# A change to a kernel

A Trainium2 kernel in raw Bass. Each change is traced through the code before it is run; then its result is given, and at the end why.

## The inputs

From the reference program:

~~~python
D_MODEL = 1024
BATCH = 1
SEQ = 256
DEPTH = 1
A_HEADS = 4
A_HEAD_DIM = 128
A_WIDTH = A_HEADS * A_HEAD_DIM
A_CHUNK = 128
B_WIDTH = 512
B_KERNEL = 31
C_HEADS = 8
C_NOPE = 64
C_ROPE = 32
C_QK_DIM = C_NOPE + C_ROPE
C_VDIM = 64
C_Q_RANK = 384
C_KV_RANK = 256
Q_BLOCK = 128
ROPE_THETA = 10000.0
N_BRANCHES = 3
N_EXPERTS = 16
EXPERT_FF = 1536
CAPACITY_FACTOR = 2
EPS = 1e-6
IN_SIZES = (
    A_WIDTH,
    A_WIDTH,
    A_WIDTH,
    A_WIDTH,
    4 * A_HEADS,
    2 * B_WIDTH,
    C_Q_RANK,
    C_KV_RANK,
    C_ROPE,
    N_BRANCHES * D_MODEL,
)
IN_WIDTH = int(sum(IN_SIZES))
IN_OFFSETS = tuple(int(o) for o in np.cumsum(IN_SIZES)[:-1])
GDN_HEADS = 4
GDN_DK = 128
GDN_DV = 128
HG_HEADS = 4
HG_DK = 128
HG_DV = 128
GDN_QK = GDN_HEADS * GDN_DK
GDN_V = GDN_HEADS * GDN_DV
HG_K = HG_HEADS * HG_DK
HG_V = HG_HEADS * HG_DV
D_MIX = GDN_V + HG_V
D_IN = 2 * GDN_QK + 2 * GDN_V + 2 * GDN_HEADS + 2 * HG_K + 2 * HG_V
CONV_K = 4
CHUNK = 64
N_EXPERTS_2 = 64
TOP_K = 8
def setup_inputs(seed=0):
    out = dict(first_inputs(seed))
    for name, value in second_inputs(seed + 1).items():
        if name != "x":
            out[name + "_2"] = value
    return out
def setup_inputs(seed=0):
    import zlib
    import numpy as np
    out = dict(_drawn_inputs(seed))
    spreads = {}
    factors = {'conv_ln_b': 8.355,
     'cq_norm_g': 6.627,
     'ckv_norm_g': 3.955,
     'q_norm_g': 7.836,
     'k_norm_g': 4.671,
     'norm1_w_2': 3.488,
     'gdn_norm_w_2': 23.901,
     'hg_lb_2': 4.297,
     'hg_norm_w_2': 21.193,
     'final_norm_w_2': 8.706,
     'a_norm_g': 7.57,
     'conv_b': 5.151,
     'conv_ln_g': 8.0,
     'ffn_norm_g': 5.501,
     'norm2_w_2': 7.29,
     'router_bias_2': 5.324}
    for name, (base, spread) in spreads.items():
        noise = np.random.default_rng([zlib.crc32(name.encode()), seed]).standard_normal(out[name].shape)
        drawn = base * np.exp(spread * noise) if base else spread * noise
        out[name] = __import__('jax').numpy.asarray(drawn.astype(out[name].dtype))
    for name, factor in factors.items():
        out[name] = (out[name] * factor).astype(out[name].dtype)
    return out
~~~

## The kernel

This version passes the check below. Parts that the changes do not touch are left out, as marked.

~~~python
from contextlib import ExitStack
import numpy as np
import concourse.bass as bass
from concourse import mybir
from concourse.alu_op_type import AluOpType as ALU
F32 = mybir.dt.float32
F32R = mybir.dt.float32r
ACT = mybir.ActivationFunctionType
AX = mybir.AxisListType
P = 128
S = 256
TT = S // P
D = 1024
KD = D // P
# ... lines 15 to 20 stand in the diff
CQR, CKR = 384, 256
# ... lines 22 to 50 left out
N_PIECES = 43 + 24 + 18 * E1 + 21 + 3
# ... lines 52 to 64 left out
def build(nc, x_in, stream_in, experts_in, vec_in, cst_in, finw_in, out, order, e1_groups=E1 // 4):
    ctx = ExitStack()
    with ctx:
# ... lines 68 to 70 left out
        def sem(name):
            if name not in sems:
                sems[name] = ctx.enter_context(nc.semaphore(name))
            return sems[name]
# ... lines 75 to 78 left out
        ring, ring_r = zip(*(twice(f"piece{i}", PC) for i in range(SLOTS)))
        x_t = sb("x_t", TT * D).ap().rearrange("p (t d) -> p t d", t=TT)
        xn_t = sb("xn_t", TT * D).ap().rearrange("p (t d) -> p t d", t=TT)
        xnT = sb("xnT", KD * S).ap().rearrange("p (k s) -> p k s", k=KD)
# ... lines 83 to 86 left out
        WORK = 16420
        work, work_r = (v.ap() for v in twice("work", WORK))
        bank = [ctx.enter_context(nc.psum_tensor(f"bank{i}", [P, 512], F32)).ap() for i in range(8)]
# ... lines 90 to 95 left out
        ident, ones, tri = C("ident"), C("ones"), C("tri")
        def cols(base, at, *dims):
            n = int(np.prod(dims))
            v = base[:, at:at + n]
            if len(dims) == 2:
                v = v.rearrange("p (a b) -> p a b", a=dims[0])
            if len(dims) == 3:
                v = v.rearrange("p (a b c) -> p a b c", a=dims[0], b=dims[1])
            if len(dims) == 4:
                v = v.rearrange("p (a b c d) -> p a b c d", a=dims[0], b=dims[1], c=dims[2])
            return v
        def spread(v, n):
            return v.unsqueeze(2).to_broadcast([v.shape[0], v.shape[1], n])
        def repeated(v, n):
            return v.unsqueeze(1).to_broadcast([v.shape[0], n, v.shape[1]])
        modc, cact = small[:, 192:240], small[:, 240:248]
        diagonal = cols(sb("diagonal", 2 * P).ap(), 0, 2, P)
# ... lines 113 to 120 left out
        def full(name):
            return products[name][1:]
        def was_emptied(name):
            return bank_emptied[products[name][0]], turns[name]
        def emptied(name):
            return bank_emptied[products[name][0]]
        def held(name):
            return bank[products[name][0]]
        class Steps:
            def __init__(self, eng, s):
                self.eng, self.s, self.n = eng, s, 0
            def mark(self, ins):
                ins.then_inc(self.s, 1)
                self.n += 1
                return self.n
            def settle(self, n=None):
                self.eng.wait_ge(self.s, self.n if n is None else n)
            def link(self, ins):
                self.mark(ins)
                self.settle()
        landed = [sem(f"landed{i}") for i in range(SLOTS)]
        piece_used = sem("piece_used")
# ... lines 143 to 148 left out
        w0 = 0
        cT = cols(work, w0, 5, S)
        hT = cols(work, w0, 4, S)
# ... lines 152 to 155 left out
        v_ext = cols(work, w0, TT, AH, AD + 1)
# ... lines 157 to 163 stand in the diff
        qk_t = cols(work, w0, TT, 2 * CH, CQK)
# ... lines 165 to 169 left out
        qkT = cols(work, w0, 2 * CH, S)
# ... lines 171 to 175 left out
        rows = {r: work[0:64, w0 + S * i:w0 + S * (i + 1)] for i, r in enumerate((0, 1, 3, 4, 5))}
# ... lines 177 to 186 stand in the diff
        smax, ssum, den = small[:, 128:144], small[:, 144:160], small[:, 160:162]
        w0 = 0
# ... lines 189 to 212 left out
        w0 = 0
# ... lines 214 to 238 left out
        w0 = 2 * TT * D
# ... lines 240 to 287 left out
        def _(pe):
# ... lines 289 to 296 stand in the diff
                    products[name] = (products[name][0], piece_used, len(order))
            def fill(name, readers=1):
                b = len(products) % 8
                products[name] = (b, bank_full[b], None)
                if to_empty[b]:
                    pe.wait_ge(bank_emptied[b], to_empty[b])
                to_empty[b] += readers
                turns[name] = to_empty[b]
                return bank[b]
# ... lines 306 to 310 left out
            def turn(name, blocks, readers=1):
                ps = fill(name, readers)
                for i, (src, n) in enumerate(blocks):
                    m = src.shape[1]
                    last = pe.transpose(ps[0:m, i * n:(i + 1) * n], src, ident[0:n, 0:n])
                complete(last, name)
# ... lines 317 to 324 left out
            def feature_major(name, blocks=2):
                w = cols(piece(name), 0, KD, S)
                ps = fill(name)
                for b in range(blocks):
                    for k in range(KD):
# ... lines 330 to 346 stand in the diff
                    for hk in range(2):
# ... lines 348 to 350 left out
            def project(name, src):
                outs = [(t, n, fill(f"{name}{t}{n}")) for t in range(TT) for n in range(2)]
                for q in range(4):
                    w = cols(piece(f"{name}{q}"), 0, 2, 1024)
                    for t, n, ps in outs:
                        for kk in range(2):
                            k = 2 * q + kk
                            last = pe.matmul(ps, src[:, k, t * P:(t + 1) * P],
                                             w[:, kk, n * 512:(n + 1) * 512],
                                             start=(k == 0), stop=(k == KD - 1))
# ... lines 361 to 370 stand in the diff
                for kb in range(TT):
                    last = pe.matmul(ps[r:r + 64, 0:S], vc_t[:, kb, h, :], probT[h % 2][:, kb, :],
                                     start=(kb == 0), stop=(kb == TT - 1))
                if h % 2:
                    complete(last, f"o{h // 2}")
            def memory(h):
# ... lines 377 to 379 left out
                for d in range(2):
                    ps = fill(f"mem{h}{d}")
                    for t in range(TT):
                        for n, (c, kt) in enumerate(parts[d][t]):
                            last = pe.matmul(ps[:, t * (AD + 1):(t + 1) * (AD + 1)], w[:, c:c + P],
                                             v_ext[:, kt, h, :], start=(n == 0),
# ... lines 386 to 401 stand in the diff
            ps = fill("gates_a")
            for half in range(2):
                for k in range(KD):
                    last = pe.matmul(ps[0:64, half * S:(half + 1) * S],
                                     w[:, k, half * 64:half * 64 + 64], xnT[:, k, :],
                                     start=(k == 0), stop=(k == KD - 1))
# ... lines 408 to 419 stand in the diff
                turn(f"ckvT{t}", [(c_t[:, t, CQR + i * P:CQR + (i + 1) * P], P) for i in range(2)])
# ... lines 421 to 439 left out
            ps = fill("conv_sum")
# ... lines 441 to 457 stand in the diff
                for t in range(TT):
# ... lines 459 to 468 stand in the diff
            for i, r in enumerate((2, 4)):
# ... lines 470 to 473 left out
            for h in range(AH):
# ... lines 475 to 481 left out
                for t in range(TT):
                    last = pe.matmul(ps[:, t * S:(t + 1) * S], fqk[:, 2 * h + 1, t * P:(t + 1) * P],
# ... lines 484 to 505 stand in the diff
# ... lines 506 to 516 left out
            pe.wait_ge(sem("merged_ready"), 4)
# ... lines 518 to 542 left out
            def drain_banks():
# ... lines 544 to 551 stand in the diff
# ... lines 552 to 611 left out
            if e1_groups > 1:
                with pe.Fori(0, e1_groups - 1) as it:
# ... lines 614 to 620 stand in the diff
            for half in range(2):
                for k in range(KD):
                    last = pe.matmul(ps[0:32, half * S:(half + 1) * S], w[:, k, half * 32:half * 32 + 32],
                                     xnT[:, k, :], start=(k == 0), stop=(k == KD - 1))
# ... lines 625 to 632 stand in the diff
# ... lines 633 to 642 left out
                for half in range(2):
# ... lines 644 to 647 left out
# ... lines 648 to 655 stand in the diff
# ... lines 656 to 679 left out
            for i in range(4):
                ps = fill(f"l2{i}")
                for b in range(2):
# ... lines 683 to 689 stand in the diff
# ... lines 690 to 702 left out
            for n in range(1, LEVELS):
# ... lines 704 to 723 left out
                for half in range(2):
                    ps = fill(f"XU{n}{half}")
                    for i in range(4 * half, 4 * half + 4):
                        last = pe.matmul(ps[:, (i % 4) * P:(i % 4 + 1) * P], Xi[:, i, :], Ui[:, i, :],
# ... lines 728 to 734 stand in the diff
# ... lines 735 to 747 left out
# ... lines 748 to 754 stand in the diff
                    turn(f"oo{t}{half}", [(o_t[:, t, (4 * half + i) * P:(4 * half + i + 1) * P], P)
# ... lines 756 to 773 left out
# ... lines 774 to 781 stand in the diff
# ... lines 782 to 924 left out
        def _(act):
# ... lines 926 to 931 left out
            def square_sums(n, updates=0):
                for t in range(TT):
                    if updates:
                        act.wait_ge(sem("x_updated"), TT * (updates - 1) + t + 1)
                    steps.mark(act.activation(xn_t[:, t, :], x_t[:, t, :], ACT.Square,
# ... lines 937 to 942 stand in the diff
            act.activation(cact, V("c"), ACT.Sigmoid).then_inc(sem("c_sig"), 1)
            for j in range(4):
                act.wait_ge(*full(f"F{j + 1}"))
                act.activation(sig_u[:, j, :], held(f"F{j + 1}")[:, S:2 * S],
                               ACT.Sigmoid).then_inc(sem("glu_gate"), 1)
# ... lines 948 to 952 left out
            for i in range(3):
                act.wait_ge(*was_emptied(f"lat{i}"))
# ... lines 955 to 959 left out
            for h in range(AH):
# ... lines 961 to 966 stand in the diff
                    ins = act.activation(v_ext[:, t, 2 * i:2 * i + 2, 0:AD],
                                         cols(held(f"vo{i}"), t * S, 2, AD), ACT.Copy)
                ins.then_inc(emptied(f"vo{i}"), 1)
            for i in range(2):
                act.wait_ge(*full(f"vo{i + 2}"))
                act.activation(so_t[:, :, S * i:S * (i + 1)], cols(held(f"vo{i + 2}"), 0, TT, S),
                               ACT.Sigmoid).then_inc(emptied(f"vo{i + 2}"), 1)
# ... lines 974 to 977 left out
            for t in range(TT):
                for i, (a, b) in enumerate(((0, CQR), (CQR, CQR + CKR))):
                    n = steps.mark(act.activation(c_t[:, t, a:b], c_t[:, t, a:b], ACT.Copy,
# ... lines 981 to 986 stand in the diff
            for half in range(2):
                for t in range(TT):
                    act.wait_ge(*full(f"uq{t}{half}"))
                    act.activation(qk_t[:, t, 4 * half:4 * half + 4, :],
                                   cols(held(f"uq{t}{half}"), 0, 4, CQK),
                                   ACT.Copy).then_inc(emptied(f"uq{t}{half}"), 1)
# ... lines 993 to 996 left out
            for t in range(TT):
                for half in range(2):
# ... lines 999 to 1002 left out
                    act.activation(vc_t[:, t, 4 * half:4 * half + 4, :], kv[:, :, CN:CN + CV],
                                   ACT.Copy).then_inc(emptied(f"ukv{t}{half}"), 1)
            steps.settle()
            for half in range(2):
                for t in range(TT):
                    act.wait_ge(*was_emptied(f"uq{t}{half}"))
# ... lines 1009 to 1014 stand in the diff
            steps.link(act.activation(usq[:, 0, :], held("conv_var")[:, 0:S], ACT.Ln, scale=1.0 / BW,
                                      bias=C("eps")))
# ... lines 1017 to 1032 stand in the diff
                    act.wait_ge(*full(f"o{h // 2 - 1}"))
# ... lines 1034 to 1042 left out
            for h in range(CH):
# ... lines 1044 to 1051 left out
                act.nop().then_inc(emptied(f"sc{h}"), 1)
# ... lines 1053 to 1083 stand in the diff
            act.activation(aff, aff, ACT.Exp).then_inc(sem("affinity_exp"), 1)
            act.wait_ge(sem("x_normed"), 2)
            act.activation(xn_high, xn_t, ACT.Copy).then_inc(sem("xn_high_ready"), 1)
# ... lines 1087 to 1161 left out
            for i in range(2):
                act.wait_ge(*was_emptied(f"S{i + 1}"))
            act.nop().then_inc(sem("gates_by_act"), 1)
            act.preload_act_table_set("silu_and_others")
# ... lines 1166 to 1171 stand in the diff
                    ins = act.activation(iB[:, 4 * t + 2 * i:4 * t + 2 * i + 2, :],
                                         cols(held(f"U{i}"), t * S, 2, P), ACT.Copy)
                ins.then_inc(emptied(f"U{i}"), 1)
# ... lines 1175 to 1185 left out
            for n in range(1, 9):
                act.wait_ge(sem("level_args"), n)
                act.activation(hE, hE, ACT.Exp).then_inc(sem("level_exps"), 1)
                if n <= 6:
                    name = f"S{n + 4}"
                    act.wait_ge(*full(name))
                    act.activation(pad2[:, 2 * (n - 1):2 * n, CONV2 - 1:], cols(held(name), 0, 2, S),
# ... lines 1193 to 1198 stand in the diff
                act.activation(z_gate[:, :, S * i:S * (i + 1)], cols(held(f"U{i + 2}"), 0, TT, S),
# ... lines 1200 to 1336 left out
        def _(dve):
# ... lines 1338 to 1351 left out
            def read_turned(name, gain):
                for t in range(TT):
                    for hk in range(2):
                        dve.wait_ge(*full(f"{name}{t}{hk}"))
                        steps.link(tt(xnT[:, 4 * hk:4 * hk + 4, t * P:(t + 1) * P],
                                      cols(held(f"{name}{t}{hk}"), 0, 4, P),
# ... lines 1358 to 1373 stand in the diff
            tt(cact, cact, V("c"), ALU.mult).then_inc(sem("c_ready"), 1)
# ... lines 1375 to 1443 left out
            dve.nop().then_inc(sem("heads_roped"), 1)
# ... lines 1445 to 1448 left out
# ... lines 1449 to 1455 stand in the diff
# ... lines 1456 to 1459 left out
            for h in range(CH + 1):
# ... lines 1461 to 1466 left out
                if h:
                    g = h - 1
                    dve.wait_ge(sem("probs_summed"), g + 1)
# ... lines 1470 to 1477 stand in the diff
                for d in range(2):
# ... lines 1479 to 1503 left out
            for h in range(AH + 1):
                if h < AH:
# ... lines 1506 to 1523 left out
# ... lines 1524 to 1530 stand in the diff
# ... lines 1531 to 1538 left out
            for i in range(2):
                dve.wait_ge(*was_emptied(f"vo{i + 2}"))
# ... lines 1541 to 1547 stand in the diff
                dve.wait_ge(*full(f"memT{t}"))
                steps.link(tt(hT[:, :, t * P:(t + 1) * P], cols(held(f"memT{t}"), 0, 4, P),
# ... lines 1550 to 1572 stand in the diff
# ... lines 1573 to 1648 left out
            def read_modulated(name, weight, shift, scale):
                steps.link(stt(scol1, scale, 1.0, weight, ALU.add, ALU.mult))
                dve.nop().then_inc(sem("scales_ready"), 1)
                for t in range(TT):
# ... lines 1653 to 1657 left out
                    tt(out_, out_, spread(shift[:, 0:4], P), ALU.add).then_inc(sem("xnT_ready"), 1)
# ... lines 1659 to 1661 left out
# ... lines 1662 to 1670 stand in the diff
            ts(oml, lb, -1.0, 1.0, ALU.mult, ALU.add).then_inc(sem("oml_ready"), 1)
            dve.wait_ge(*was_emptied("rows2"))
# ... lines 1673 to 1777 left out
# ... lines 1778 to 1784 stand in the diff
# ... lines 1785 to 1823 left out
# ... lines 1824 to 1830 stand in the diff
# ... lines 1831 to 1837 left out
            for i in range(4):
# ... lines 1839 to 1845 stand in the diff
# ... lines 1846 to 2006 left out
            for t in range(TT):
                dve.wait_ge(sem("rstd_ready"), 4 + t + 1)
                stt(xn_t[:, t, :], x_t[:, t, :], rstd[:, t:t + 1], finw, ALU.mult,
# ... lines 2010 to 2015 stand in the diff
                pool.wait_ge(piece_used, it * 72 + max(first1 + 6 + 18 * (j - 2), first1 + 12 if j == 2 else 1))
# ... lines 2017 to 2030 left out
            for j in range(1, 4):
# ... lines 2032 to 2037 stand in the diff
                        pool.wait_ge(sem("U_ready"), 2)
                    else:
                        pool.wait_ge(*full(f"X{n - 1}{i}"))
# ... lines 2041 to 2045 left out
            nc.gpsimd.tensor_tensor(x_low, xn_t, x_high, ALU.subtract).then_inc(sem("x_low_ready"), 1)
        @block.sync
        def _(sp):
            sp.dma_start(x_t, x_in.rearrange("o (t p) d -> p (o t) d", p=P)).then_inc(inputs_landed, 16)
# ... lines 2050 to 2070 stand in the diff
                if g < N_GROUPS:
                    slots = GROUPS[g][1]
                    if slots[-1] // 8 >= rounds_known:
                        rounds_known = slots[-1] // 8 + 1
                        sp.wait_ge(sem("owners_known"), rounds_known)
# ... lines 2076 to 2131 left out
    ada = a["w_ada_2"][0]
# ... lines 2133 to 2211 left out
    order = []
    n_pieces = kw.pop("n_pieces")
# ... lines 2214 to 2233 left out
    order = make(nc, n_pieces=N_PIECES)
# ... lines 2235 to 2237 left out
~~~

## The check

Each version is built for the chip and then run in the instruction-level simulator with its race detector on. The run must end, and the outputs must be finite and agree with the reference within bounds. A version can fail by a data race, a semaphore race, a deadlock, NaN or inf, wrong values, a read of memory that it has not written, or a refusal by the build. The simulator fills memory that was never written with NaN and refuses most reads of bytes that still belong to an earlier tile.

## Change 1, to the kernel above

~~~diff
--- before.py
+++ after.py
@@ -15,6 +15,14 @@
 EPS = 1e-6
 PC = 2048
 SLOTS = 12
+N_MIX1, MIX1_SLOTS = 59, 9
+LATER = [(N_MIX1 - 9 + i) % 9 for i in range(5)] + [9, 10, 11] + [(N_MIX1 - 4 + i) % 9 for i in range(4)]
+def slot_of(n):
+    return n % MIX1_SLOTS if n < N_MIX1 else LATER[(n - N_MIX1) % SLOTS]
+def landings(n):
+    if n < N_MIX1:
+        return n // MIX1_SLOTS + 1
+    return sum(1 for i in range(N_MIX1) if i % MIX1_SLOTS == slot_of(n)) + (n - N_MIX1) // SLOTS + 1
 AH, AD = 4, 128
 BW, BK = 512, 31
 CH, CQK, CN, CR, CV = 8, 96, 64, 32, 64
@@ -157,7 +165,7 @@
         w0 += TT * AH * (AD + 1)
         so_t = cols(work, w0, TT, AH * AD)
         w0 += TT * AH * AD
-        gsig, gtmp = cols(work, w0, 3, 512), cols(work, w0 + 1536, 2, 512)
+        gtmp = cols(work, w0 + 1536, 2, 512)
         u_pad = cols(work, w0, 4, S + BK - 1)
         w0 += 4 * (S + BK - 1)
         sig_u = cols(work, w0, 4, S)
@@ -177,10 +185,8 @@
         rows[2] = rows[0]
         w0 += 5 * S
         assert w0 <= WORK, w0
-        at_gates = 5 * S + 8 * S + TT * (AH * (AD + 1) + AH * AD) + 5 * 512
-        gate_high = [work_r[:, a:a + PC] for a in (at_gates, at_gates + PC, 13 * S)]
-        gx_high, gx_low = (cols(work_r, at_gates + PC * (2 + i), KD, S) for i in range(2))
-        assert at_gates + 4 * PC <= WORK
+        def branch_gate(i, j):
+            return ring[MIX1_SLOTS + i].ap()[:, 512 * j:512 * (j + 1)]
         ones_row = C("ones", 0, 1).to_broadcast([P, S])
         rs_c, ss_c, hss, hrs = small[:, 4:8], small[:, 8:12], small[:, 16:24], small[:, 24:32]
         qkss, qkrs, acol, fcol = small[:, 32:64], small[:, 64:96], small[:, 96:112], small[:, 112:128]
@@ -289,8 +295,8 @@
             def piece(name):
                 n = len(order)
                 order.append(name)
-                pe.wait_ge(landed[n % SLOTS], 16 * (n // SLOTS + 1))
-                return ring[n % SLOTS].ap()
+                pe.wait_ge(landed[slot_of(n)], 16 * landings(n))
+                return ring[slot_of(n)].ap()
             def release(ins, name=None):
                 ins.then_inc(piece_used, 1)
                 if name:
@@ -330,17 +336,14 @@
                         last = pe.matmul(ps[:, b * S:(b + 1) * S], w[:, k, b * P:(b + 1) * P],
                                          xnT[:, k, :], start=(k == 0), stop=(k == KD - 1))
                 release(last, name)
-            def feature_major_by_parts(name, n, w_high):
-                piece(name)
-                pe.wait_ge(sem("gate_rest"), n)
-                wh, wl = cols(w_high, 0, KD, S), cols(ring_r[(len(order) - 1) % SLOTS].ap(), 0, KD, S)
-                ps = fill(name)
-                for b in range(2):
-                    for k in range(KD):
-                        for i, (w, x) in enumerate(((wh, gx_high), (wh, gx_low), (wl, gx_high))):
-                            last = pe.matmul(ps[:, b * S:(b + 1) * S], w[:, k, b * P:(b + 1) * P], x[:, k, :],
-                                             start=(k == 0 and i == 0), stop=(k == KD - 1 and i == 2))
-                release(last, name)
+            def half_of(name, b):
+                w = cols(piece(name) if b == 0 else ring[slot_of(order.index(name))].ap(), 0, KD, S)
+                ps = fill(name) if b == 0 else held(name)
+                for k in range(KD):
+                    last = pe.matmul(ps[:, b * S:(b + 1) * S], w[:, k, b * P:(b + 1) * P], xnT[:, k, :],
+                                     start=(k == 0), stop=(k == KD - 1))
+                if b:
+                    release(last, name)
             def turn_x(name, n):
                 pe.wait_ge(sem("x_normed"), n)
                 for t in range(TT):
@@ -361,10 +364,11 @@
                         if q == 3 and (t, n) != (1, 1):
                             complete(last, f"{name}{t}{n}")
                     release(last, f"{name}11" if q == 3 else None)
-            def attend(h):
+            def turn_probs(h):
                 pe.wait_ge(sem("probs_ready"), h + 1)
                 turn(f"pT{h}", [(prob[h % 2][:, t, kb * P:(kb + 1) * P], P)
                                 for kb in range(TT) for t in range(TT)])
+            def attend(h):
                 pe.wait_ge(sem("probsT_ready"), h + 1)
                 ps = fill(f"o{h // 2}") if h % 2 == 0 else held(f"o{h // 2}")
                 r = 64 * (h % 2)
@@ -386,16 +390,19 @@
                                              stop=(n == len(parts[d][t]) - 1))
                     complete(last, f"mem{h}{d}")
             modulated = [0]
-            def modulate(count):
-                for _ in range(count):
-                    name = f"ada{modulated[0]}"
-                    modulated[0] += 1
-                    w = cols(piece(name), 0, KD, S)
-                    ps = fill(name)
-                    for k in range(KD):
-                        last = pe.matmul(ps[:, 0:S], cact[:, k:k + 1].to_broadcast([P, P]), w[:, k, :],
-                                         start=(k == 0), stop=(k == KD - 1))
-                    release(last, name)
+            def modulate():
+                i = modulated[0]
+                modulated[0] += 1
+                n = len(order)
+                order.append(f"ada{i}")
+                pe.wait_ge(sem("modulation_summed"), i + 1)
+                name = f"mod{i // 4}"
+                ps = fill(name) if i % 4 == 0 else held(name)
+                for b in range(2):
+                    c = 2 * (i % 4) + b
+                    last = pe.matmul(ps[:, c:c + 1], ring[slot_of(n)].ap()[:, b * P:(b + 1) * P], ones[:, 0:1],
+                                     start=True, stop=True)
+                release(last, name if i % 4 == 3 else None)
             pe.wait_ge(inputs_landed, 48)
             turn_x("xT", 1)
             w = cols(piece("F0"), 0, KD, S)
@@ -408,12 +415,22 @@
             release(last, "gates_a")
             for i in range(1, 5):
                 feature_major(f"F{i}")
+                if i == 3:
+                    modulate()
             for i, n in enumerate((256, 256, 160)):
                 token_major(f"lat{i}", n)
+                if i != 1:
+                    modulate()
             for i in range(5, 9):
                 feature_major(f"F{i}")
+                if i % 2 == 0:
+                    modulate()
             for i in range(4):
                 token_major(f"vo{i}", 256)
+                if i % 2:
+                    modulate()
+            feature_major("g00")
+            modulate()
             pe.wait_ge(sem("latents_normed"), 1)
             for t in range(TT):
                 turn(f"cqT{t}", [(c_t[:, t, i * P:(i + 1) * P], P) for i in range(3)])
@@ -441,17 +458,23 @@
             for j in range(4):
                 last = pe.matmul(ps[:, 0:S], ones, uc[:, j, :], start=(j == 0), stop=(j == 3))
             complete(last, "conv_sum")
-            pe.wait_ge(sem("c_ready"), 1)
-            modulate(6)
+            feature_major("g01")
+            modulate()
+            feature_major("g02")
+            for _ in range(3):
+                modulate()
+            half_of("g10", 0)
+            pe.wait_ge(sem("heads_roped"), 1)
+            for g in range(4):
+                for t in range(TT):
+                    turn(f"hT{g}{t}", [(qk_t[:, t, 4 * g + i, :], P) for i in range(4)])
+                if g == 1:
+                    half_of("g10", 1)
             pe.wait_ge(sem("conv_squared"), 1)
             ps = fill("conv_var")
             for j in range(4):
                 last = pe.matmul(ps[:, 0:S], ones, usq[:, j, :], start=(j == 0), stop=(j == 3))
             complete(last, "conv_var")
-            pe.wait_ge(sem("heads_roped"), 1)
-            for g in range(4):
-                for t in range(TT):
-                    turn(f"hT{g}{t}", [(qk_t[:, t, 4 * g + i, :], P) for i in range(4)])
             pe.wait_ge(sem("headsT_ready"), 8)
             for h in range(CH):
                 ps = fill(f"sc{h}")
@@ -459,10 +482,15 @@
                     last = pe.matmul(ps[:, t * S:(t + 1) * S], qkT[0:CQK, h, t * P:(t + 1) * P],
                                      qkT[0:CQK, CH + h, :], start=True, stop=True)
                 complete(last, f"sc{h}")
-                if h % 2:
-                    modulate(1)
+                if h:
+                    turn_probs(h - 1)
+                half_of(("g11", "g12", "g20", "g21")[h // 2], h % 2)
                 if h:
                     attend(h - 1)
+            turn_probs(CH - 1)
+            for _ in range(4):
+                modulate()
+            half_of("g22", 0)
             attend(CH - 1)
             pe.wait_ge(sem("gate_rows"), 1)
             ps = fill("gate_cols")
@@ -484,22 +512,17 @@
                                      fqk[:, 2 * h, :], start=True, stop=True)
                 complete(last, f"kq{h}")
                 if h:
-                    modulate(1)
+                    half_of(*(("g22", 1), ("g30", 0), ("g30", 1))[h - 1])
                     memory(h - 1)
-            modulate(1)
+            half_of("g31", 0)
             memory(AH - 1)
-            modulate(2)
+            half_of("g31", 1)
+            feature_major("g32")
             pe.wait_ge(sem("memory_normed"), 1)
             for t in range(TT):
                 turn(f"memT{t}", [(h_t[:, t, h, :], P) for h in range(AH)])
             for j in range(4):
-                for i in range(3):
-                    if j == 0:
-                        feature_major(f"g{j}{i}")
-                    else:
-                        feature_major_by_parts(f"g{j}{i}", 3 * (j - 1) + i + 1, gate_high[i])
                 if j == 0:
-                    pe.wait_ge(sem("gx_low"), 1)
                     pe.wait_ge(sem("conv_out"), 1)
                     pe.wait_ge(sem("memT_ready"), 2)
                     pe.wait_ge(sem("oT_ready"), 4)
@@ -544,8 +567,8 @@
                 for b in range(8):
                     pe.wait_ge(bank_emptied[b], to_empty[b])
             def piece_in_loop(n, it, rounds):
-                pe.wait_ge(landed[n % SLOTS], it * (16 * rounds) + 16 * (n // SLOTS + 1))
-                return ring[n % SLOTS].ap()
+                pe.wait_ge(landed[slot_of(n)], it * (16 * rounds) + 16 * landings(n))
+                return ring[slot_of(n)].ap()
             drain_banks()
             first1 = len(order)
             pe.nop().then_inc(sem("scattered"), 1)
@@ -614,7 +637,6 @@
                     group1(it, False)
             group1(e1_groups - 1, True)
             pe.wait_ge(sem("scatter_read"), 4 * e1_groups + 1)
-            modulate(2)
             turn_x("xV", 3)
             w = cols(piece("S0"), 0, KD, S)
             ps = fill("rows2")
@@ -625,8 +647,11 @@
             release(last, "rows2")
             for i in range(1, 5):
                 feature_major(f"S{i}")
+                if i % 2 == 0:
+                    modulate()
             for i in range(2):
                 token_major(f"U{i}", S)
+                modulate()
             def weighted_keys(n):
                 if n:
                     pe.wait_ge(sem("level_ready"), n)
@@ -648,8 +673,12 @@
                     complete(last, f"hl{n}{half}")
             for i in range(5, 11):
                 feature_major(f"S{i}")
+                if i == 5:
+                    modulate()
                 if i >= 6:
                     weighted_keys(i - 6)
+                for _ in range({6: 1, 7: 2}.get(i, 0)):
+                    modulate()
             for i in range(2, 6):
                 token_major(f"U{i}", S)
                 weighted_keys(i + 3)
@@ -683,7 +712,6 @@
                     last = pe.matmul(ps[:, b * S:(b + 1) * S], ones, qk_ss[:, 2 * i + b, :],
                                      start=True, stop=True)
                 complete(last, f"l2{i}")
-            modulate(3)
             pe.wait_ge(sem("qk_unit"), 1)
             for h in range(GH):
                 ps = fill(f"kk{h}")
@@ -728,7 +756,6 @@
                                          start=True, stop=True)
                     complete(last, f"XU{n}{half}")
             pe.wait_ge(sem("U_ready"), 2 * LEVELS)
-            modulate(1)
             pe.wait_ge(sem("vb_ready"), 1)
             def per_head(name, terms):
                 ps = fill(name)
@@ -748,7 +775,6 @@
             per_head("wS", lambda h: [(wT[:, h, :], S1[:, h, :])])
             pe.wait_ge(sem("vnew_ready"), 1)
             per_head("oA1", lambda h: [(qd[:, h, :], S1[:, h, :]), (attnT[:, 2 * h + 1, :], vnew[:, h, :])])
-            modulate(2)
             pe.wait_ge(sem("o_ready"), 1)
             for t in range(TT):
                 for half in range(2):
@@ -774,8 +800,8 @@
             drain_banks()
             first2 = len(order)
             def next_piece(n):
-                pe.wait_ge(landed[n % SLOTS], 16 * (n // SLOTS + 1))
-                return ring[n % SLOTS].ap()
+                pe.wait_ge(landed[slot_of(n)], 16 * landings(n))
+                return ring[slot_of(n)].ap()
             order.extend(["sha", "shb", "shd"])
             for part in range(2):
                 w = cols(next_piece(first2 + part), 0, 4, 2 * DE)
@@ -937,6 +963,13 @@
                                               accum_out=sq_sum[:, t:t + 1]))
                 steps.settle()
                 inverse_root(rstd, sq_sum, D).then_inc(sem("rstd_ready"), 1)
+            def read_modulation(q):
+                act.wait_ge(*full(f"mod{q}"))
+                act.activation(modc[:, 8 * q:8 * q + 8], held(f"mod{q}")[:, 0:8],
+                               ACT.Copy).then_inc(emptied(f"mod{q}"), 1)
+            def read_gate(i, j):
+                act.wait_ge(*full(f"g{j}{i}"))
+                act.activation(branch_gate(i, j), held(f"g{j}{i}"), ACT.Copy).then_inc(emptied(f"g{j}{i}"), 1)
             act.preload_act_table_set("natural_log_exp_and_others")
             square_sums(1)
             act.preload_act_table_set("sigmoid_and_others")
@@ -961,6 +994,8 @@
                 act.wait_ge(*full(f"F{h + 5}"))
                 act.activation(fqk[:, 2 * h:2 * h + 2, :], cols(held(f"F{h + 5}"), 0, 2, S),
                                ACT.Copy).then_inc(emptied(f"F{h + 5}"), 1)
+                if h == 1:
+                    read_modulation(0)
             for i in range(2):
                 act.wait_ge(*full(f"vo{i}"))
                 for t in range(TT):
@@ -981,6 +1016,8 @@
                                                   scale=rs_c[:, 2 * i + t:2 * i + t + 1]))
             steps.settle()
             act.nop().then_inc(sem("latents_normed"), 1)
+            read_gate(0, 0)
+            read_modulation(1)
             act.wait_ge(sem("forget_abs"), 1)
             steps.link(act.activation(rows[4], rows[4], ACT.Exp, scale=-1.0))
             act.activation(rows[4], rows[4], ACT.Ln, bias=1.0).then_inc(sem("forget_log"), 1)
@@ -1009,6 +1046,21 @@
             act.activation(qk_sq, qk_t, ACT.Square).then_inc(sem("heads_squared"), 1)
             act.wait_ge(sem("head_sums"), 1)
             inverse_root(qkrs, qkss, CQK).then_inc(sem("head_rstd"), 1)
+            read_gate(1, 0)
+            read_gate(2, 0)
+            read_modulation(2)
+            for g in range(4):
+                for t in range(TT):
+                    act.wait_ge(*full(f"hT{g}{t}"))
+                    ins = act.activation(qkT[0:CQK, 4 * g:4 * g + 4, t * P:(t + 1) * P],
+                                         cols(held(f"hT{g}{t}"), 0, 4, P)[0:CQK], ACT.Copy)
+                    ins.then_inc(emptied(f"hT{g}{t}"), 1)
+                if g == 1:
+                    read_gate(0, 1)
+            for g in range(4):
+                for t in range(TT):
+                    act.wait_ge(*was_emptied(f"hT{g}{t}"))
+            act.nop().then_inc(sem("headsT_ready"), 8)
             act.wait_ge(sem("conv_centred"), 1)
             act.activation(usq, uc, ACT.Square).then_inc(sem("conv_squared"), 1)
             act.wait_ge(*full("conv_var"))
@@ -1017,16 +1069,6 @@
             steps.link(act.activation(usq[:, 0, :], usq[:, 0, :], ACT.Exp, scale=-0.5))
             act.nop().then_inc(emptied("conv_var"), 1)
             act.nop().then_inc(sem("conv_rstd"), 1)
-            for g in range(4):
-                for t in range(TT):
-                    act.wait_ge(*full(f"hT{g}{t}"))
-                    ins = act.activation(qkT[0:CQK, 4 * g:4 * g + 4, t * P:(t + 1) * P],
-                                         cols(held(f"hT{g}{t}"), 0, 4, P)[0:CQK], ACT.Copy)
-                    ins.then_inc(emptied(f"hT{g}{t}"), 1)
-            for g in range(4):
-                for t in range(TT):
-                    act.wait_ge(*was_emptied(f"hT{g}{t}"))
-            act.nop().then_inc(sem("headsT_ready"), 8)
             def read_attention(h):
                 act.wait_ge(*full(f"pT{h}"))
                 if h >= 2:
@@ -1053,31 +1095,31 @@
                 act.nop().then_inc(sem("probs_summed"), 1)
                 if h:
                     read_attention(h - 1)
+                if h % 2:
+                    read_gate(*((1, 1), (2, 1), (0, 2), (1, 2))[h // 2])
             read_attention(CH - 1)
+            read_modulation(3)
             act.wait_ge(sem("floor_rows"), 1)
             act.activation(rows[4], rows[4], ACT.Exp, scale=-1.0).then_inc(sem("gate_rows"), 1)
             for h in range(AH):
                 act.wait_ge(sem("weight_args"), h + 1)
                 act.activation(warg[h % 2], warg[h % 2], ACT.Exp).then_inc(sem("weight_exps"), 1)
+                if h == 1:
+                    read_gate(2, 2)
+            read_gate(0, 3)
             act.wait_ge(sem("memory_sums"), 1)
             inverse_root(hrs, hss, AD).then_inc(sem("memory_rstd"), 1)
             act.preload_act_table_set("sigmoid_and_others")
             act.wait_ge(sem("conv_affine"), 1)
             act.activation(usq, uc, ACT.Sigmoid).then_inc(sem("conv_sig"), 1)
-            act.wait_ge(*full("memT1"))
-            act.activation(gx_high, xnT, ACT.Copy).then_inc(sem("gx_high"), 1)
-            for j in range(4):
-                for i in range(3):
-                    act.wait_ge(*full(f"g{j}{i}"))
-                    if j:
-                        act.wait_ge(sem("merged_ready"), j)
-                    steps.link(act.activation(gsig[:, i, :], held(f"g{j}{i}"), ACT.Sigmoid))
-                    act.nop().then_inc(emptied(f"g{j}{i}"), 1)
-                    act.nop().then_inc(sem("branch_gate"), 1)
-                    if j < 3:
-                        n = order.index(f"g{j + 1}{i}")
-                        act.wait_ge(landed[n % SLOTS], 16 * (n // SLOTS + 1))
-                        act.activation(gate_high[i], ring[n % SLOTS].ap(), ACT.Copy).then_inc(sem("gate_high"), 1)
+            for i in range(3):
+                if i:
+                    act.wait_ge(*full(f"g3{i}"))
+                    act.activation(branch_gate(i, 3), held(f"g3{i}"), ACT.Sigmoid).then_inc(emptied(f"g3{i}"), 1)
+                for j in range(3 if i else 4):
+                    act.wait_ge(*was_emptied(f"g{j}{i}"))
+                early = ring[MIX1_SLOTS + i].ap()[:, 0:(1536 if i else PC)]
+                act.activation(early, early, ACT.Sigmoid).then_inc(sem("branch_gates"), 1)
             act.preload_act_table_set("natural_log_exp_and_others")
             square_sums(2, updates=1)
             act.wait_ge(sem("logits_shifted"), 1)
@@ -1166,6 +1208,7 @@
             for i in range(2):
                 put(f"S{i + 3}", wide(hq)[:, 512 * i:512 * (i + 1)], func=ACT.Silu)
             act.nop().then_inc(sem("gates_by_act"), 1)
+            read_modulation(4)
             for i in range(2):
                 act.wait_ge(*full(f"U{i}"))
                 for t in range(TT):
@@ -1193,6 +1236,7 @@
                                    ACT.Copy).then_inc(emptied(name), 1)
                 if n == 2:
                     put("hx", wide(ATx))
+                    read_modulation(5)
             act.preload_act_table_set("silu_and_others")
             for i in range(4):
                 act.wait_ge(*full(f"U{i + 2}"))
@@ -1358,16 +1402,6 @@
                                       spread(gain[:, 4 * hk:4 * hk + 4], P), ALU.mult))
                         dve.nop().then_inc(emptied(f"{name}{t}{hk}"), 1)
                         dve.nop().then_inc(sem("xnT_ready"), 1)
-            read_parts = [0]
-            def read_modulation(count):
-                for _ in range(count):
-                    i = read_parts[0]
-                    read_parts[0] += 1
-                    dve.wait_ge(*full(f"ada{i}"))
-                    tt(diagonal, cols(held(f"ada{i}"), 0, 2, P), repeated(ident, 2),
-                       ALU.mult).then_inc(emptied(f"ada{i}"), 1)
-                    dve.wait_ge(*was_emptied(f"ada{i}"))
-                    steps.link(dve.tensor_reduce(modc[:, 2 * i:2 * i + 2], diagonal, AX.X, ALU.add))
             scale_x(1)
             read_turned("xT", V("mix_g"))
             dve.wait_ge(sem("c_sig"), 1)
@@ -1449,7 +1483,6 @@
             steps.settle()
             dve.nop().then_inc(emptied("conv_sum"), 1)
             dve.nop().then_inc(sem("conv_centred"), 1)
-            read_modulation(6)
             dve.wait_ge(sem("conv_rstd"), 1)
             steps.link(tt(uc, uc, usq[:, 0:1, :].to_broadcast([P, 4, S]), ALU.mult))
             for j in range(4):
@@ -1470,8 +1503,6 @@
                     steps.link(dve.reciprocal(ssum[:, 2 * g:2 * g + 2], ssum[:, 2 * g:2 * g + 2]))
                     steps.link(tt(prob[g % 2], prob[g % 2], spread(ssum[:, 2 * g:2 * g + 2], S), ALU.mult))
                     dve.nop().then_inc(sem("probs_ready"), 1)
-                if h < CH and h % 2:
-                    read_modulation(1)
             dve.wait_ge(*full("gate_cols"))
             gc = held("gate_cols")[:, 0:256].rearrange("p (i t r) -> p i t r", i=2, t=TT)
             for i, o in enumerate((acol, fcol)):
@@ -1524,7 +1555,6 @@
                     dve.nop().then_inc(sem("weights_ready"), 1)
                 if h:
                     combine(h - 1)
-                    read_modulation(1)
             hv = h_t.rearrange("p t h d -> p (t h) d")
             h_sq = cols(warg[0], 0, 6, AD), cols(warg[1], 0, 2, AD)
             steps.mark(tt(h_sq[0], hv[:, 0:6, :], hv[:, 0:6, :], ALU.mult))
@@ -1541,7 +1571,6 @@
             steps.link(tt(h_t.rearrange("p t h d -> p (t h d)"), h_t.rearrange("p t h d -> p (t h d)"),
                           so_t.rearrange("p t d -> p (t d)"), ALU.mult))
             dve.nop().then_inc(sem("memory_normed"), 1)
-            read_modulation(2)
             dve.wait_ge(sem("conv_sig"), 1)
             tt(uc, uc, usq, ALU.mult).then_inc(sem("conv_out"), 1)
             for t in range(TT):
@@ -1550,23 +1579,17 @@
                               spread(V("a_g"), P), ALU.mult))
                 dve.nop().then_inc(emptied(f"memT{t}"), 1)
                 dve.nop().then_inc(sem("memT_ready"), 1)
-            dve.wait_ge(sem("gx_high"), 1)
-            tt(gx_low, xnT, gx_high, ALU.subtract).then_inc(sem("gx_low"), 1)
             for j in range(4):
                 for i in range(3):
                     dve.wait_ge(*full(f"y{j}{i}_"))
-                    dve.wait_ge(sem("branch_gate"), 3 * j + i + 1)
+                    dve.wait_ge(sem("branch_gates"), i + 1)
+                    dve.wait_ge(*was_emptied(f"g{j}{i}"))
                     mj = merged[:, 2 * j:2 * j + 2, :].rearrange("p b s -> p (b s)")
-                    steps.link(tt(mj if i == 0 else gtmp[:, i - 1, :], gsig[:, i, :], held(f"y{j}{i}_"),
+                    steps.link(tt(mj if i == 0 else gtmp[:, i - 1, :], branch_gate(i, j), held(f"y{j}{i}_"),
                                   ALU.mult))
                     dve.nop().then_inc(emptied(f"y{j}{i}_"), 1)
                     if i:
                         steps.link(tt(mj, mj, gtmp[:, i - 1, :], ALU.add))
-                    if j < 3:
-                        n = order.index(f"g{j + 1}{i}")
-                        dve.wait_ge(sem("gate_high"), 3 * j + i + 1)
-                        tt(ring_r[n % SLOTS].ap(), ring[n % SLOTS].ap(), gate_high[i],
-                           ALU.subtract).then_inc(sem("gate_rest"), 1)
                 dve.nop().then_inc(sem("merged_ready"), 1)
             for t in range(TT):
                 for n in range(2):
@@ -1662,9 +1685,10 @@
             tt(lb, V("lb0"), V("lb1"), ALU.subtract).then_inc(sem("lb_diff"), 1)
             steps.mark(dve.memset(pad2[:, :, 0:CONV2 - 1], 0.0))
             scale_x(3)
+            for q in range(4):
+                dve.wait_ge(*was_emptied(f"mod{q}"))
             steps.link(tt(modc[:, 0:32], modc[:, 0:32], V("b_ada", 0, 32), ALU.add))
             read_modulated("xV", V("n1w"), modc[:, 0:8], modc[:, 8:16])
-            read_modulation(2)
             steps.mark(dve.memset(wide(hQ), 0.0))
             steps.mark(dve.memset(wide(hK), 0.0))
             dve.wait_ge(sem("gates_by_act"), GATES_BY_ACT["lb"])
@@ -1778,7 +1802,6 @@
             steps.mark(tt(k, k, r[:, 4 * S:8 * S], ALU.mult))
             steps.settle()
             dve.nop().then_inc(sem("qk_unit"), 1)
-            read_modulation(3)
             steps.link(tt(LT, attnT, dec, ALU.mult))
             for h in range(GH):
                 dve.wait_ge(*full(f"kk{h}"))
@@ -1824,7 +1847,6 @@
             steps.settle()
             steps.link(tt(kbe, k_t[:, 4:8, :], spread(ecol, P), ALU.mult))
             dve.nop().then_inc(sem("vb_ready"), 1)
-            read_modulation(1)
             dve.wait_ge(*full("wS"))
             steps.link(tt(vnew, uu[:, 4:8, :], cols(held("wS"), 0, 4, P), ALU.subtract))
             dve.nop().then_inc(emptied("wS"), 1)
@@ -1839,7 +1861,8 @@
                 dve.wait_ge(*was_emptied(f"U{i + 2}"))
             steps.link(tt(wide(o_t), wide(o_t), wide(z_gate), ALU.mult))
             dve.nop().then_inc(sem("o_ready"), 1)
-            read_modulation(2)
+            for q in (4, 5):
+                dve.wait_ge(*was_emptied(f"mod{q}"))
             tt(modc[:, 32:48], modc[:, 32:48], V("b_ada", 32, 48), ALU.add).then_inc(sem("mod_ready"), 1)
             for t in range(TT):
                 for half in range(2):
@@ -2010,6 +2033,19 @@
                     ALU.mult).then_inc(sem("out_ready"), 1)
         @block.gpsimd
         def _(pool):
+            steps = Steps(pool, sem("pool_steps"))
+            def sum_modulation(first, n_parts):
+                for i in range(first, first + n_parts):
+                    n = order.index(f"ada{i}")
+                    pool.wait_ge(landed[slot_of(n)], 16 * landings(n))
+                    w = cols(ring[slot_of(n)].ap(), 0, KD, S)
+                    steps.link(nc.gpsimd.tensor_tensor(w, w, spread(cact, S), ALU.mult))
+                    steps.link(nc.gpsimd.tensor_tensor(w[:, 0:4, :], w[:, 0:4, :], w[:, 4:8, :], ALU.add))
+                    steps.link(nc.gpsimd.tensor_tensor(w[:, 0:2, :], w[:, 0:2, :], w[:, 2:4, :], ALU.add))
+                    ins = nc.gpsimd.tensor_tensor(w[:, 0, :], w[:, 0, :], w[:, 1, :], ALU.add)
+                    ins.then_inc(sem("modulation_summed"), 1)
+            pool.wait_ge(sem("c_ready"), 1)
+            sum_modulation(0, 16)
             pool.wait_ge(sem("xg_read"), KD)
             first1 = order.index("e0gu0")
             def load_tokens(it, j):
@@ -2032,6 +2068,7 @@
                 load_tokens(e1_groups - 1, j)
                 if j == 1:
                     load_back(e1_groups - 1)
+            sum_modulation(16, 8)
             for n in range(1, LEVELS):
                 for i in range(2):
                     if n == 1:
@@ -2050,21 +2087,33 @@
             sp.dma_start(cst, cst_in).then_inc(inputs_landed, 16)
             sp.dma_start(vec, vec_in).then_inc(inputs_landed, 16)
             n_pieces = len(order)
-            for n in range(min(SLOTS, n_pieces)):
-                sp.dma_start(ring[n % SLOTS].ap(), stream_in[n]).then_inc(landed[n % SLOTS], 16)
-            full_rounds = n_pieces // SLOTS
-            if full_rounds > 1:
-                with sp.Fori(1, full_rounds) as i:
-                    for s in range(SLOTS):
-                        sp.wait_ge(piece_used, i * SLOTS + (s + 1 - SLOTS))
-                        sp.dma_start(ring[s].ap(), stream_in[i * SLOTS + s]).then_inc(landed[s], 16)
-            for n in range(max(full_rounds, 1) * SLOTS, n_pieces):
+            assert order.index("e0gu0") == N_MIX1
+            for n in range(N_MIX1):
+                if n >= MIX1_SLOTS:
+                    sp.wait_ge(piece_used, n + 1 - MIX1_SLOTS)
+                sp.dma_start(ring[slot_of(n)].ap(), stream_in[n]).then_inc(landed[slot_of(n)], 16)
+            for m in range(SLOTS):
+                if m < 5:
+                    sp.wait_ge(piece_used, N_MIX1 - 9 + m + 1)
+                elif m < 8:
+                    sp.wait_ge(sem("merged_ready"), 4)
+                else:
+                    sp.wait_ge(piece_used, N_MIX1 - 4 + (m - 8) + 1)
+                n = N_MIX1 + m
+                sp.dma_start(ring[slot_of(n)].ap(), stream_in[n]).then_inc(landed[slot_of(n)], 16)
+            full_rounds = (n_pieces - N_MIX1) // SLOTS
+            with sp.Fori(1, full_rounds) as i:
+                for m in range(SLOTS):
+                    sp.wait_ge(piece_used, i * SLOTS + (N_MIX1 + m + 1 - SLOTS))
+                    sp.dma_start(ring[LATER[m]].ap(), stream_in[i * SLOTS + (N_MIX1 + m)]
+                                 ).then_inc(landed[LATER[m]], 16)
+            for n in range(N_MIX1 + full_rounds * SLOTS, n_pieces):
                 sp.wait_ge(piece_used, n + 1 - SLOTS)
-                sp.dma_start(ring[n % SLOTS].ap(), stream_in[n]).then_inc(landed[n % SLOTS], 16)
+                sp.dma_start(ring[slot_of(n)].ap(), stream_in[n]).then_inc(landed[slot_of(n)], 16)
             def expert_piece(n, s, part):
                 e = sp.value_load(owner[0:1, s:s + 1], min_val=0, max_val=E2 - 1)
                 sp.wait_ge(piece_used, n + 1 - SLOTS)
-                sp.dma_start(ring[n % SLOTS].ap(), experts_in[e * 3 + part]).then_inc(landed[n % SLOTS], 16)
+                sp.dma_start(ring[slot_of(n)].ap(), experts_in[e * 3 + part]).then_inc(landed[slot_of(n)], 16)
             rounds_known = 0
             n = n_pieces
             for g in range(N_GROUPS + 1):
~~~

### Trace

1. The diff, hunk by hunk.
 - Constants: `N_MIX1`=59, `MIX1_SLOTS`=9, `LATER`, `slot_of`, `landings`.
 - `gsig`, `gate_high`, `gx_high` and `gx_low` go; `branch_gate(i, j)` lives in ring slots 9 to 11.
 - PE: `piece` uses the new slot map; `half_of` replaces `feature_major_by_parts`; `attend` is split into `turn_probs` and `attend`; `modulate` becomes two one-column matmuls on a piece summed by Pool.
 - PE order: gates g00 to g32 and the ada pieces move among other work; conv_var moves after the hT turns.
 - ACT: `read_modulation`, `read_gate`, one late sigmoid pass; the qkT copies move before conv_squared.
 - DVE: `read_modulation` and the weight splitting go; waits on `branch_gates` and on mod banks come in.
 - Pool: `sum_modulation` works in place in the ring. SP: a new load schedule.

2. Does the count 59 hold at `assert order.index("e0gu0") == N_MIX1`? Calls of `modulate` before the experts: F3 gives 1, lat0 and lat2 make 3, F6 and F8 make 5, vo1 and vo3 make 7, g00 makes 8, g01 makes 9, three after g02 make 12, four after `turn_probs(CH - 1)` make 16. The old code gave 6+4+3+1+2 = 16 there too. All twelve gate names occur once. `N_PIECES` splits as 43+24+18·E1+21+3, and 21 is S0–S10, U0–U5 and four output pieces, so the first mixer owns 43 and 43+16 = 59. Later calls: S2, S4, U0, U1, S5, S6, S7 twice = 8, total 24. The assert holds.

3. SP slots. Pieces 0 to 58 use n%9, and load n waits `piece_used` ≥ n−8, the previous user of that slot. `LATER` = 5,6,7,8,0,9,10,11,1,2,3,4. For m=0, slot 5 was piece 50's and the wait is 51; for m=4, slot 0 was piece 54's and the wait is 55; m=5..7 wait `merged_ready` 4, after DVE's last gate read; m=8, slot 1, piece 55, wait 56; m=11, slot 4, piece 58, wait 59. Round i=1, m=0 waits 60, the release of piece 59, which held the same slot. `landings(59)` counts pieces 5,14,…,50 = 6, plus 1 = 7; `landings(64)`, slot 9, is 1. The counts match the DMAs issued to each slot.

4. Are releases in piece order, since SP counts them? `half_of` opens a piece and releases it in its second half. Between g10's halves come only turns; between those of g11, g12, g20 and g21, score, turn and attend products; between g22's, attend(7), gate_cols, negA0, kq0, negA1 and kq1; between g30's, memory, negA3 and kq3; between g31's, memory. None opens a piece. In-order release stands.

5. Pool's in-place sum. It waits `c_ready`, then the piece's `landed`. Each of three operations is followed by `steps.link`, so each Pool read of what the previous operation wrote is semaphore-ordered. The last raises `modulation_summed`; PE waits i+1; PE's matmul raises `piece_used`, which SP needs before overwriting. All operands are SBUF. Shapes: w is [128,8,256], `spread(cact, S)` the same.

6. Values: column o is the sum over p of the k-sum, and `matmul(ps[:, c:c + 1], ring[:, b*P:...], ones[:, 0:1])` computes that. c = 2(i%4)+b lands in `modc[:, 8q+c]`, the old 2i+b. `start=True` on each column clears bits of the bank, but the PSUM page of the Trainium skill says bits and not data are cleared, and no column accumulates over matmuls. Correct.

7. Can a mod bank wrap before its fourth part? A wrap within 8 fills would make PE wait for an emptying that needs PE. mod0: F4, lat0, lat1, lat2, F5, F6 = 6. mod1: vo0–vo3, g00 = 5. mod2: g02 = 1. mod3: none. mod4: S3, S4, U0, U1 = 4. mod5: S6, two hl0, S7, `hx` = 5, inside eight; part of `weighted_keys` is left out. No wrap on the printed lines.

8. ACT waits against PE order. mod0 is read after F6, and PE completes it right after F6. g00 and mod1 are read after `latents_normed`; PE has issued both before waiting on it. g01, g02 and mod2 precede the hT turns on both engines; g10 is read after hT11 and completed there. PE's conv_var waits `conv_squared`, which ACT raises after the hT copies; the copies need only `heads_roped`. DVE raises that before centring, so hT11, which takes conv_sum's bank, finds it emptied without needing PE.

9. Attention fills: sc0=0, g11=1, sc1=2, pT0=3, o0=4, sc2=5, pT1=6, g12=7, sc3=8, pT2=9, o1=10, sc4=11, pT3=12. The old order gave sc0, sc1, ada6, pT0=3, o0=4, … pT3=12: the same density with the gate in place of ada. At h=1 ACT does read_attention(0), then g11, whose second half precedes attend(0) on PE. No cycle.

10. It drains.

11. Gate buffers. `read_gate` covers (0..2,0), (0,1), (1,1), (2,1), (0,2), (1,2), (2,2), (0,3); the pass writes (1,3) and (2,3) directly and sigmoids columns 0:2048 for i=0, 0:1536 otherwise, after `was_emptied` of each copy. DVE waits `branch_gates` i+1 and `was_emptied(g{j}{i})`, which covers j=3. Every byte is written before it is read; no slot above 8 takes a DMA before `merged_ready` 4.

12. Does the early qkT copy clobber something conv_var formerly protected? The offsets of `usq` and `uc` are left out. DVE reads `usq[:,0]` after `conv_rstd` with no link to the qkT copies in the old order, so an overlap there would already have raced. PE finished conv_sum before hT, so conv inputs are consumed. No fault is visible.

13. Late part: mod4 is read before U0, but U0 and U1 reuse the banks of xV10 and xV11, which DVE and, before it reads mod4, ACT empty, so PE reaches ada19. mod5 is read at n=2; fills up to `hx` reuse S2, mod4, S3, S4, U0, all read by then. DVE waits mod0–3 before adding `b_ada` and mod4, mod5 before the second add.

14. Weighing: slot counts, release order, bank turns and engine order all close. The riskiest new access is Pool's in-place write in the ring, closed by `pe.wait_ge(sem("modulation_summed"), i + 1)` and `piece_used`. The residue is the unprinted aliasing around qkT and the unprinted part of `weighted_keys`. A pass is forecast.

Verdict before the run: it passes the check (chance of passing: 80 in 100).

### Result

The version passed the check. It also gave the right result on a Trainium2 chip.

## Why change 1 passed

A near version deadlocked:

~~~text
DeadlockException: Deadlock detected!
simulate(): machine quiescent with 58 timeline(s) still parked — deadlock:
  core 0 I-10180: parked on SemWait { wait: SyncWait { sync_type: semaphore, id: 123, ant_name: Some("landed7"), wait_mode: sem_ge_imm, wait_value: Some(80), wait_reg: None }, receive_overhead_ns: 35 }
  core 0 I-10449: parked on SemWait { wait: SyncWait { sync_type: semaphore, id: 128, ant_name: Some("piece_used"), wait_mode: sem_ge_imm, wait_value: Some(35), wait_reg: None }, receive_overhead_ns: 0 }
[cut]
~~~

From that version to this one:

~~~diff
--- before.py
+++ after.py
@@ -462,13 +462,13 @@
             modulate()
             feature_major("g02")
-            modulate()
+            for _ in range(3):
+                modulate()
             half_of("g10", 0)
-            modulate()
-            modulate()
             pe.wait_ge(sem("heads_roped"), 1)
             for g in range(4):
                 for t in range(TT):
                     turn(f"hT{g}{t}", [(qk_t[:, t, 4 * g + i, :], P) for i in range(4)])
-            half_of("g10", 1)
+                if g == 1:
+                    half_of("g10", 1)
             pe.wait_ge(sem("conv_squared"), 1)
             ps = fill("conv_var")
@@ -489,7 +489,7 @@
                     attend(h - 1)
             turn_probs(CH - 1)
-            half_of("g22", 0)
             for _ in range(4):
                 modulate()
+            half_of("g22", 0)
             attend(CH - 1)
             pe.wait_ge(sem("gate_rows"), 1)
@@ -1056,4 +1056,6 @@
                                          cols(held(f"hT{g}{t}"), 0, 4, P)[0:CQK], ACT.Copy)
                     ins.then_inc(emptied(f"hT{g}{t}"), 1)
+                if g == 1:
+                    read_gate(0, 1)
             for g in range(4):
                 for t in range(TT):
@@ -1062,5 +1064,4 @@
             act.wait_ge(sem("conv_centred"), 1)
             act.activation(usq, uc, ACT.Square).then_inc(sem("conv_squared"), 1)
-            read_gate(0, 1)
             act.wait_ge(*full("conv_var"))
             steps.link(act.activation(usq[:, 0, :], held("conv_var")[:, 0:S], ACT.Ln, scale=1.0 / BW,
@@ -1104,5 +1105,5 @@
                 act.wait_ge(sem("weight_args"), h + 1)
                 act.activation(warg[h % 2], warg[h % 2], ACT.Exp).then_inc(sem("weight_exps"), 1)
-                if h == 2:
+                if h == 1:
                     read_gate(2, 2)
             read_gate(0, 3)
~~~

The tightest place is g10's bank across the eight hT turns. `fill` takes bank `len(products) % 8`, so counting g10 as 0, hT00 to hT30 are 1 to 7 and hT31 is 8: g10's bank again. Its fill waits for the emptying that `read_gate(0, 1)` gives, and that read waits for g10's second half.

The passing version runs `half_of("g10", 1)` after four turns and reads the gate after hT11's copy, both before hT31.

The near version put the second half after all eight turns, so hT31's fill would wait for a read that needs PE's own later matmuls; but PE stops even earlier, at hT21, which takes mod2's bank: ACT's read of mod2 waits for `piece_used` 35, only 34 releases have come, and g10's stands behind the turns. Its ACT read also stood after the hT copies and `conv_squared`, so moving the PE half alone would still block.

The message fits: `piece_used` 35 and `landed7` 80 both point to piece 43, whose slot last held piece 34. Pieces g10, ada10, ada11 would be 32 to 34 if three pieces lie in the left-out part. Then 34 releases precede g10's. I-10180 is likely Pool waiting for ada15; PE's own line is cut.

The near version also opened ada pieces between g10's halves, so releases left piece order, on which SP's count relies. What that alone would do is not run. The deciding rule is the code's.

The trace in hindsight. The deciding passage is step 8's "g10 is read after hT11 and completed there", with step 4's "None opens a piece". Step 8 checked hT11 against conv_sum's bank but did not carry the count on to hT31, which takes g10's bank; the reason was only half stated. One clause of step 8 is too narrow: the copies need not only `heads_roped` but also, through the fills of hT11 and hT31, the emptying of conv_sum's and g10's banks. Step 2's piece split, step 7's and 13's `weighted_keys`, and step 12's aliasing rest on left-out lines. The simulator pass settles these doubts for the check, and the separate chip run gave the right result.

To carry over. When a product's matmuls are split around other work, count the fills between its halves and up to its read: if the count brings its bank round before the reader can run, the filling engine waits on itself.
